# A change to a kernel

A Trainium2 kernel in raw Bass. Each change is traced through the code before it is run; then its result is given, and at the end why.

## The inputs

From the reference program:

~~~python
D_MODEL = 1024
BATCH = 1
SEQ = 256
DEPTH = 1
CTX_LEN = 256
GRID_W = 64
EPS = 1e-6
N_MOD = 6
GDN_HEADS = 8
GDN_HEAD_DIM = 128
GDN_WIDTH = GDN_HEADS * GDN_HEAD_DIM
GDN_CHUNK = 64
CONV_SIZE = 3
GLA_HEADS = 4
GLA_KEY_DIM = D_MODEL // 2
GLA_VALUE_DIM = D_MODEL
GLA_DK = GLA_KEY_DIM // GLA_HEADS
GLA_DV = GLA_VALUE_DIM // GLA_HEADS
GLA_GATE_RANK = 16
GLA_GATE_NORMALIZER = 16.0
GLA_CHUNK = 64
N_EXPERTS = 32
TOP_K = 4
D_EXPERT = D_MODEL
SWIGLU_LIMIT = 7.0
SWIGLU_ALPHA = 1.702
MOE_BLOCK = 128
IN_SPLITS = (GDN_WIDTH, GDN_WIDTH, GDN_WIDTH, GDN_WIDTH, 2 * GDN_HEADS, 2 * GDN_HEADS,
             GLA_KEY_DIM, GLA_KEY_DIM, GLA_VALUE_DIM, GLA_VALUE_DIM, 2 * GLA_GATE_RANK, 2 * D_MODEL)
D_IN = 4 * GDN_WIDTH + 4 * GDN_HEADS + 2 * GLA_KEY_DIM + 2 * GLA_VALUE_DIM + 2 * GLA_GATE_RANK + 2 * D_MODEL
F32 = jnp.float32
_first_inputs = first_inputs
_narrow_inputs = first_inputs
D_MIX = D_MODEL
N_HEADS_A = 8
HEAD_DIM_A = 64
Q_BLOCK = 128
N_HEADS_B = 8
def setup_inputs(seed=0):
    out = dict(first_inputs(seed))
    for name, value in second_inputs(seed + 1).items():
        if name != "x":
            out[name + "_2"] = value
    return out
def setup_inputs(seed=0):
    import zlib
    import numpy as np
    out = dict(_drawn_inputs(seed))
    spreads = {}
    factors = {'q_lat_norm_2': 4.714, 'conv_b_2': 6.953}
    for name, (base, spread) in spreads.items():
        noise = np.random.default_rng([zlib.crc32(name.encode()), seed]).standard_normal(out[name].shape)
        drawn = base * np.exp(spread * noise) if base else spread * noise
        out[name] = __import__('jax').numpy.asarray(drawn.astype(out[name].dtype))
    for name, factor in factors.items():
        out[name] = (out[name] * factor).astype(out[name].dtype)
    return out
~~~

## The kernel

This version passes the check below. Parts that the changes do not touch are left out, as marked.

~~~python
from contextlib import ExitStack
import numpy as np
import concourse.bass as bass
from concourse import mybir
P = 128
D = 1024
KT = D // P
L = 256
NTILE = 2 * L // P
EPS = 1e-6
NMOD = 6
HA = 8
# ... lines 13 to 17 left out
NE = 32
TOPK = 4
EXPERT_RING = 12
SLOTS = 64
LIMIT = 7.0
ALPHA = 1.702
UNIT = 256
FILL = 48
HALF = 4
# ... lines 27 to 31 left out
U32 = mybir.dt.uint32
# ... lines 33 to 35 left out
AX = mybir.AxisListType.X
class Chain:
    def __init__(self, eng, sem, base=0):
        self.eng, self.sem, self.n = eng, sem, base
    def __call__(self, ins, n=1):
        ins.then_inc(self.sem, n)
        self.n += n
        self.eng.wait_ge(self.sem, self.n)
        return ins
# ... lines 45 to 55 left out
    def sb(self, name, shape, dt=F32):
        return self.ctx.enter_context(self.nc.sbuf_tensor(self.stage + name, shape, dt))
    def ps(self, name, shape, dt=F32):
        return self.ctx.enter_context(self.nc.psum_tensor(self.stage + name, shape, dt))
    def sem(self, name):
        self.used.append(self.nc.alloc_semaphore(name=self.stage + name))
        return self.used[-1]
    def sems(self, name, n):
        return [self.sem(f"{name}{i}") for i in range(n)]
def wide(ap, n):
    return ap.rearrange("p (o x) -> p o x", o=1).to_broadcast([ap.shape[0], n, ap.shape[1]])
def deep(ap, n):
    return ap.rearrange("p (x o) -> p x o", o=1).to_broadcast([ap.shape[0], ap.shape[1], n])
NWHOLE = 3 * HB
FILL_AT = {"mix_in": (0, 2), "delta_scan": (2, 16), "linear": (16, 32), "merge": (32, FILL)}
class Filler:
    def __init__(self, s, A, S):
        self.A, self.S = A, S
# ... lines 74 to 76 left out
        self.done, self.copied = s.sem("fill_done"), s.sem("fill_copied")
# ... lines 78 to 113 left out
def mix_in_stage(nc, A, C, S):
# ... lines 115 to 118 left out
    with Scope(nc, "mix_in_") as s:
        wm = s.sb("wm", [P, HEAD - 1, KT, 512])
        ring = s.sb("pj_ring", [P, 2, KT, UNIT])
# ... lines 122 to 127 left out
        ss, rstd = s.sb("ss", [P, NTILE]), s.sb("rstd", [P, NTILE])
# ... lines 129 to 134 left out
        al = s.sb("al", [32, 1])
        x, nx, u, w, r, m, g, bs = (s.sb("gate_" + n, [32, 2 * L]) for n in ("x", "nx", "u", "w", "r", "m", "g", "beta"))
# ... lines 137 to 142 stand in the diff
        junk = S.pq[:].rearrange("p a b -> p (a b)")[:, 0:D]
        pm = [s.ps(f"pm{n}", [P, 512]) for n in range(2)]
        pj = s.ps("pj", [P, 2, 2, 512])
        pc, small = s.ps("pc", [P, 512]), s.ps("small", [P, 512])
        s_cc, s_c, s_z, s_const, s_x, s_gb, s_w, s_w2 = (s.sem("cond_in"), s.sem("cond_silu"), s.sem("cond_zero"), s.sem("tables_in"),
                                                         s.sem("x_in"), s.sem("gate_bias_in"), s.sems("mod_first_in", HEAD),
                                                         s.sems("mod_later_in", 2))
        s_full, s_free = s.sems("pm_full", 2), s.sems("pm_free", 2)
        s_col, s_ss, s_rv, s_rs, s_xn = s.sem("columns"), s.sem("squares"), s.sem("mean_square"), s.sem("rstd"), s.sem("xn")
# ... lines 152 to 157 stand in the diff
        COL_READY = {4: 1, 5: 1, 6: 1, 7: 1, 10: 2, 11: 2}
        SPREAD_READY = {8: "b4", 9: "b5"}
# ... lines 160 to 180 left out
        with nc.Block() as block:
            @block.sync
            def _(sp):
# ... lines 184 to 193 left out
                for n in range(HEAD):
                    sp.dma_start(wm[:, n] if n < HEAD - 1 else first, A.w_mod[:, n * 512:(n + 1) * 512].rearrange("(k p) n -> p k n", p=P)).then_inc(s_w[n], 16)
                    if n == 0:
                        sp.dma_start(xc, A.xall.rearrange("t p d -> p t d")).then_inc(s_x, 16)
                        for dst, src in ((C.const, A.consts), (bcol, A.b_mod_col), (gmix, A.norm_mix_col),
                                         (gffn, A.norm_ffn_col), (sel, A.sel)):
                            sp.dma_start(dst[:], src).then_inc(s_const, 16)
                unit(0)
                unit(1)
                sp.dma_start(cw[:], A.conv_w_col).then_inc(s_cw, 16)
# ... lines 204 to 209 stand in the diff
                sp.dma_start(S.g2, A.b_mod[:, 5 * D:6 * D].to_broadcast([P, D])).then_inc(s_gb, 16)
                unit(2)
# ... lines 212 to 221 left out
                F0, F1 = FILL_AT["mix_in"]
# ... lines 223 to 226 left out
                for d in range(2):
                    sp.dma_start(A.decay_rows[d].rearrange("t h n -> h t n"),
                                 rows[d][8 * d:8 * d + 8].rearrange("h (t n) -> h t n", n=P)).then_inc(s_o, 16)
                    sp.dma_start(A.beta_rows[d].rearrange("t h n -> h t n"),
                                 bs[16 + 8 * d:24 + 8 * d].rearrange("h (t n) -> h t n", n=P)).then_inc(s_o, 16)
                    sp.dma_start(A.decay_ends.rearrange("o (h d t) -> d (o h) t", h=HA, d=2)[d],
                                 ends[8 * d:8 * d + 8, d, :]).then_inc(s_o, 16)
# ... lines 234 to 240 stand in the diff
                    b = see_pm(act, f"u{n}")
# ... lines 242 to 246 left out
                def turned(t):
# ... lines 248 to 251 left out
                def project(n):
# ... lines 253 to 259 left out
                    for j in range(2):
                        t = 2 * unit_at(n) + j
                        dst = S.pq[:, t, :] if latent(n) else S.pkv[:, t - 8, :]
# ... lines 263 to 320 left out
            def _(pe):
# ... lines 322 to 413 left out
                    i.then_inc(s_full[TURN[f"q{n}"][0]], 1)
# ... lines 415 to 420 stand in the diff
                done = {"taps": 0}
                def convolve(n):
# ... lines 423 to 425 left out
                    for dr, dc in TAPS:
                        for j in range(2):
                            t = 2 * unit_at(n) + j
                            out = S.pq[:, t, :] if image_only else S.pkv[:, t - 8, :]
                            for image in ((True,) if image_only or dr else (True, False)):
                                cols = slice(L, 2 * L) if image else slice(0, L)
                                dst = out if image_only else out[:, cols]
# ... lines 433 to 472 left out
                def gates(u0):
                    for n in (u0, u0 + 1):
                        b = see_pm(v, f"b{n}")
                        dst = S.g[:, n // 6, 512 * (n % 2):512 * (n % 2) + 512]
# ... lines 477 to 547 left out
def delta_scan_stage(nc, A, C, S):
# ... lines 549 to 580 left out
    RING = 6
# ... lines 582 to 609 left out
        bank = [s.ps(f"bank{b}", [P, HALF, P]) for b in range(RING)]
        fbank = [s.ps(f"fill_bank{b}", [P, 2 * L]) for b in range(2)]
        full, free = s.sems("bank_full", RING), s.sems("bank_free", RING)
        F0, F1 = FILL_AT["delta_scan"]
        s_in, s_row = s.sem("tables_in"), s.sems("rows_in", 2)
        s_sk, s_sv, s_qs, s_sqk, s_sqq = (s.sem(n) for n in ("k_silu", "v_silu", "q_silu", "k_squared", "q_squared"))
        s_ln, s_rtk, s_rtq, s_nk, s_nq = (s.sem(n) for n in ("logs", "k_roots", "q_roots", "k_normed", "q_normed"))
        s_mk, s_dm = s.sems("mask_added", 2), s.sems("decay_done", 2)
        s_x0, s_z = s.sem("x_start"), s.sem("tl_zeroed")
        s_bs, s_bl, s_sub, s_xs, s_xl = s.sems("m_stored", 2), s.sem("m_in"), s.sems("column", 2), s.sems("x_stored", 2), s.sems("x_in", 2)
# ... lines 620 to 1021 left out
def linear_attention_stage(nc, A, C, S):
# ... lines 1023 to 1028 left out
    F0, F1 = FILL_AT["linear"]
# ... lines 1030 to 1038 left out
    RING = 6
    TURN = {u: (i % RING, i // RING) for i, u in enumerate(USES)}
    with Scope(nc, "linear_") as s:
# ... lines 1042 to 1048 left out
        pick = s.sb("pick", [P, 2, 2, P], I32)
# ... lines 1050 to 1060 left out
        ex = [halves(z[d]) for d in d2]
# ... lines 1062 to 1066 left out
        bank = [s.ps(f"bank{b}", [P, 4, P]) for b in range(RING)]
        fbank = [s.ps(f"fill_bank{b}", [P, 2 * L]) for b in range(2)]
        full, free = s.sems("bank_full", RING), s.sems("bank_free", RING)
        s_in, s_tab, s_x = s.sem("gate_w_in"), s.sem("tables_in"), s.sem("projections_in")
        s_z, s_w, s_ln, s_l, s_gt, s_gc, s_rest, s_gl = (s.sems(n, 2) for n in (
            "z_biased", "exp_abs", "softplus", "log_gate", "tile_sums", "chunk_sums", "exponent", "end_decay"))
        s_ex, s_m = s.sems("exped", 2), s.sems("scaled", 2)
# ... lines 1074 to 1092 left out
        with nc.Block() as block:
            @block.sync
            def _(sp):
                sp.dma_start(wg[:], A.gate_w).then_inc(s_in, 16)
                sp.dma_start(bg[:], A.gate_b).then_inc(s_in, 16)
                sp.dma_start(gv[:], A.fill_whole[NH:].rearrange("c p n -> p c n")).then_inc(s_x, 16)
                sp.dma_start(sm[:], A.scan_masks[:, 0:2]).then_inc(s_tab, 16)
                sp.dma_start(smc[:], A.scan_masks[:, 2:4, L:2 * L]).then_inc(s_tab, 16)
                sp.dma_start(gq[:], A.fill_latent[0:NH].rearrange("c p n -> p c n")).then_inc(s_x, 16)
                sp.dma_start(gk[:], A.fill_whole[0:NH].rearrange("c p n -> p c n")).then_inc(s_x, 16)
                sp.dma_start(pick[:], A.pick_masks).then_inc(s_tab, 16)
                for f in range(F0, F1):
                    if f >= F0 + 2:
                        fills.store(sp, f - 2)
                    fills.load(sp, f + 2)
                for f in range(F1 - 2, F1):
                    fills.store(sp, f)
                fills.all_stored(sp, F1)
            @block.gpsimd
            def _(g):
                for d in d2:
                    m = g.memset(at[d][:], 0.0)
                m.then_inc(s_zero, 1)
# ... lines 1116 to 1248 left out
            def _(v):
# ... lines 1250 to 1316 left out
                for d in d2:
                    for c in range(2):
                        for t in range(2):
# ... lines 1320 to 1322 left out
                            v.copy_predicated(at[d][:, t], wide(pick[:, d, c, :], NH), b[:]).then_inc(freesem(("att", d, t, c)), 1)
                for d in d2:
# ... lines 1325 to 1349 stand in the diff
                sp.dma_start(gain[:], A.head_gains).then_inc(s_in, 16)
                sp.dma_start(pz[:, 0:HA], A.fill_latent[HB:HB + HA].rearrange("c p n -> p c n")).then_inc(s_in, 16)
# ... lines 1352 to 1359 left out
                sp.dma_start(pz[:, HA:2 * HA], A.fill_latent[HB + HA:HB + 2 * HA].rearrange("c p n -> p c n")).then_inc(s_in, 16)
                S.fill.load(sp, F0 + 5)
                weights(1, 0)
                S.fill.load(sp, F0 + 6)
# ... lines 1364 to 1376 stand in the diff
                keep(F0)
                keep(F0 + 1)
                for n, (r, first, width) in enumerate(((ra, 0, P), (rb, 4, 2 * P))):
                    act.wait_ge(s_ss, n + 1)
# ... lines 1381 to 1385 left out
                    act.activation(r[:], r[:], ACT.Exp, scale=-0.5).then_inc(s_rt, 1)
                act.wait_ge(s_in, 48)
                act.activation(pz[:, 0:16, :], pz[:, 0:16, :], ACT.Silu).then_inc(s_sil, 1)
                for f in range(F0 + 2, F1):
# ... lines 1390 to 1401 stand in the diff
                fill = lambda f: S.fill.multiply(pe, f, fbank(f))
                fill(F0)
                fill(F0 + 1)
                pe.wait_ge(s_sq, 1)
# ... lines 1406 to 1414 left out
                m.then_inc(s_ss, 1)
                for f in range(F0 + 2, F0 + 6):
# ... lines 1417 to 1429 stand in the diff
                                          src[:, k, :], start=(k == 0), stop=(k == KT - 1))
                    m.then_inc(s_pa, 1)
                pe.wait_ge(s_wo, 16)
                pe.wait_ge(s_y, 1)
                for t in range(2):
                    for h in range(2):
# ... lines 1436 to 1438 left out
                        m.then_inc(s_t, 1)
                for t in range(2):
                    pe.wait_ge(s_h, 1 + t)
                    for k in range(KT):
# ... lines 1443 to 1448 stand in the diff
                v.tensor_tensor(sqb[:], S.ob[:], S.ob[:], ALU.mult).then_inc(s_sqb, 1)
                v.wait_ge(s_in, 48)
                v.wait_ge(s_rt, 1)
# ... lines 1452 to 1463 stand in the diff
                    m = v.tensor_tensor(y[:, 2 * b:2 * b + 2, :], bank[b][:], pz[:, 16 + 2 * b:18 + 2 * b, :], ALU.mult)
                link(m)
                v.wait_ge(s_pa, 2)
                for b in range(4):
                    m = v.tensor_tensor(sq[:, 2 * b:2 * b + 2, :], bank[4 + b][:], pz[:, 24 + 2 * b:26 + 2 * b, :], ALU.mult)
# ... lines 1469 to 1475 stand in the diff
                        link(v.tensor_tensor(S.xn[:, t, c], bank[2 * t + h][:].rearrange("p a n -> p (a n)"),
# ... lines 1477 to 1599 stand in the diff
        src = A.w_gu[bass.ds(e, 1), n * P:(n + 1) * P, :].rearrange("e p n -> (e p) n")
    else:
        m = n - KT
        src = A.w_down[bass.ds(e, 1), 2 * m * P:2 * (m + 1) * P, :].rearrange("e (a p) n -> p (e a) n", p=P)
        dst = dst.rearrange("p (a n) -> p a n", a=2)
    sp.dma_start(dst, src).then_inc(S.landed[n], 16)
def expert_stage(nc, A, C, S):
    RING = EXPERT_RING
# ... lines 1608 to 1611 left out
    with Scope(nc, "expert_") as s:
        bsel = s.sb("bsel", [3 * NE, 2 * SLOTS], BF16)
        iota, shift, pick, bparts = S.slot, S.shift, S.pick, S.bparts
        sel = s.sb("sel", [P, 2, 2, SLOTS])
        selw = s.sb("selw", [P, 2, 3, SLOTS])
        put = S.put[:].rearrange("p (e h x) n -> p e h (x n)", e=2, h=2)[:, :, :, 0:L]
# ... lines 1618 to 1624 left out
        landed, ring = S.landed, S.ring
# ... lines 1626 to 1634 left out
        def passes(eng, body):
            count = eng.value_load(S.count[0:1, 0:1], min_val=0, max_val=L)
# ... lines 1637 to 1639 left out
        with nc.Block() as block:
            @block.sync
            def _(sp):
# ... lines 1643 to 1653 left out
                count = sp.value_load(S.count[0:1, 0:1], min_val=0, max_val=L)
# ... lines 1655 to 1658 left out
            def _(g):
                g.sem_inc(s_used, RING)
                g.sem_inc(s_ac, 2)
                def body(p):
                    with g.Fori(0, PAIRS) as i:
                        it = p * PAIRS + i
                        for j in range(2):
                            g.wait_ge(s_used, it * PER + (1 if j == 0 else RING))
                            g.tensor_copy(bsel[:, j * SLOTS:(j + 1) * SLOTS],
                                          pick[:, bass.ds(i * (2 * SLOTS) + j * SLOTS, SLOTS)]).then_inc(s_bs, 1)
                passes(g, body)
# ... lines 1670 to 1819 left out
        junk = s.sb("junk", [P, D])
        ss, rstd = s.sb("ss", [P, 2]), s.sb("rstd", [P, 2])
        s_in, s_v, s_a = s.sem("in"), s.sem("chain"), s.sem("act")
        with nc.Block() as block:
            @block.sync
            def _(sp):
                sp.dma_start(gf[:], A.final_norm_g.to_broadcast([P, D])).then_inc(s_in, 16)
            @block.scalar
            def _(act):
                for t in range(2):
                    act.wait_ge(s_v, 3 + t)
                    act.activation(junk[:], S.x[:, t, :], ACT.Square, accum_out=ss[:, t:t + 1]).then_inc(s_a, 1)
                    act.wait_ge(s_a, t + 1)
                act.wait_ge(s_v, 6)
                act.activation(rstd[:], ss[:], ACT.Sqrt).then_inc(s_a, 1)
            @block.vector
            def _(v):
                link = Chain(v, s_v)
                for t in range(2):
                    link(v.tensor_tensor(S.acc[:, t, :], S.acc[:, t, :], S.g2, ALU.mult))
                for t in range(2):
                    link(v.tensor_tensor(S.x[:, t, :], S.x[:, t, :], S.acc[:, t, :], ALU.add))
                v.wait_ge(s_a, 2)
                link(v.tensor_scalar(ss[:], ss[:], 1.0 / D, EPS, ALU.mult, ALU.add))
                link(v.reciprocal(ss[:], ss[:]))
                v.wait_ge(s_a, 3)
                v.wait_ge(s_in, 16)
                for t in range(2):
                    v.scalar_tensor_tensor(S.g[:, t, :], S.x[:, t, :], rstd[:, t:t + 1], gf[:], ALU.mult, ALU.mult)
H2 = 8
HD = 64
NOPE, ROPE = 64, 32
QL, KVL = 384, 256
WA = H2 * HD
# ... lines 1854 to 1861 left out
        s_in, s_w = s.sem("in"), s.sems("w_in", 3)
        stat, rstd, junk = s.sb("stat", [P, 12]), s.sb("rstd", [P, 12]), s.sb("junk", [P, D])
# ... lines 1864 to 1872 left out
                def _(sp):
                    sp.dma_start(gcol[:], A.gains2_col).then_inc(s_in, 16)
                    for u, (c, n) in enumerate(COLS):
                        if u >= 3:
                            sp.wait_ge(s_p, 2 * (u - 2))
                        sp.dma_start(wi[:, u % 3, :, 0:n], A.w_in_2[:, c:c + n]
                                     .rearrange("(k p) n -> p k n", p=P)).then_inc(s_w[u % 3], 16)
                @block.scalar
                def _(act):
                    for t in range(2):
                        act.activation(junk[:], S.x[:, t, :], ACT.Square, accum_out=stat[:, t:t + 1]).then_inc(s_a, 1)
                        act.wait_ge(s_a, t + 1)
                    act.wait_ge(s_v, 2)
                    act.activation(rstd[:, 0:2], stat[:, 0:2], ACT.Sqrt).then_inc(s_a, 1)
                    for u, (c, n) in enumerate(COLS):
                        for t in range(2):
                            b = 2 * u + t
                            act.wait_ge(s_p, b + 1)
                            act.activation(proj[:, t, c:c + n], pj[b % 4][:, 0:n], ACT.Copy).then_inc(s_c, 1)
# ... lines 1892 to 1932 left out
        bias = s.sb("bias", [P, H2, 2, L])
        wo = s.sb("wo", [P, KT, D])
        gpost = s.sb("gpost", [P, D])
        s_wo = s.sem("wo_in")
# ... lines 1937 to 1950 left out
                def _(sp):
                    sp.dma_start(wuq[:], A.w_uq.rearrange("(k p) n -> p k n", p=P)).then_inc(s_in, 16)
                    sp.dma_start(wukv[:], A.w_ukv.rearrange("(k p) n -> p k n", p=P)).then_inc(s_in, 16)
                    sp.dma_start(rope[:], A.rope).then_inc(s_in, 16)
                    sp.dma_start(bias[:], A.key_bias).then_inc(s_wo, 16)
                    sp.dma_start(wo[:], A.w_o.rearrange("(k p) n -> p k n", p=P)).then_inc(s_wo, 16)
                    sp.dma_start(gpost[:], A.norm_mix_post.to_broadcast([P, D])).then_inc(s_wo, 16)
                @block.gpsimd
                def _(g):
                    g.memset(qz[:], 0.0).then_inc(s_z, 1)
# ... lines 1961 to 2251 left out
        stat, rstd, junk = s.sb("stat", [P, 4]), s.sb("rstd", [P, 4]), s.sb("junk", [P, D])
# ... lines 2253 to 2260 left out
        py = [s.ps(f"py{n}", [P, 512]) for n in range(4)]
# ... lines 2262 to 2266 left out
        (s_in, s_a, s_v, s_t, s_h, s_k, s_z, s_y, s_c, s_out) = (s.sem(n) for n in (
            "in", "act", "chain", "turned", "hT_done", "taps", "zeroed", "down_done", "y_copied", "out"))
        with nc.Block() as block:
            @block.sync
            def _(sp):
                sp.dma_start(gcol[:], A.norm_ffn_pre_col).then_inc(s_in, 16)
                sp.dma_start(cw[:], A.conv_2_col).then_inc(s_in, 16)
                sp.dma_start(gpost[:], A.norm_ffn_post.to_broadcast([P, D])).then_inc(s_in, 16)
                with sp.Fori(0, FT // 2) as i:
                    for z in range(2):
                        sp.wait_ge(up[z], i + 1)
                        sp.dma_start(wu[:, z], A.w_up_units[bass.ds(i * 2 + z, 1)]
                                     .rearrange("u p k n -> p (u k) n")).then_inc(u_in[z], 16)
                        sp.wait_ge(d_free[z], i + 1)
                        sp.dma_start(wd[:, z, :], A.w_down_2[bass.ds(i * (2 * P) + z * P, P), :]).then_inc(d_in[z], 16)
                for t in range(2):
                    sp.wait_ge(s_v, 8 + 2 * t)
                    sp.dma_start(out[0, t * P:(t + 1) * P, :], y[:, t, :]).then_inc(s_out, 16)
                sp.wait_ge(s_out, 32)
            @block.gpsimd
            def _(g):
                for z in range(2):
                    g.sem_inc(up[z], 1)
                    g.sem_inc(d_free[z], 1)
                g.memset(zero[:], 0.0).then_inc(s_z, 1)
# ... lines 2292 to 2400 left out
def build(nc, A, out):
    with Scope(nc) as s:
        C, S = Bag(), Bag()
        C.const = s.sb("const", [P, 2, P])
        C.ident, C.ones = C.const[:, 0, :], C.const[:, 1, :]
        C.eps = s.sb("eps", [P, 1])
        S.a2, S.b2 = s.sb("a2", [P, KT]), s.sb("b2", [P, KT])
        S.g = s.sb("gates", [P, 2, D])
        S.g1, S.g2 = S.g[:, 0, :], S.g[:, 1, :]
        with Scope(nc) as mix:
# ... lines 2411 to 2419 left out
            S.ob = mix.sb("ob", [P, HB * 2, L])
# ... lines 2421 to 2427 stand in the diff
            S.pick = S.fill.w[:].rearrange("p a k n -> p (a k n)")[0:3 * NE]
            S.slot, S.shift = mix.sb("slot_number", [P, SLOTS]), mix.sb("pass_start", [P, L // SLOTS])
# ... lines 2430 to 2436 stand in the diff
        attend_stage(nc, A, C, S)
        feed_forward_stage(nc, A, C, S, out)
def layouts(x):
# ... lines 2440 to 2444 left out
    part = lambda i: w_in[:, cuts[i]:cuts[i + 1]]
    cols = np.concatenate([part(0), part(1), part(2)], axis=1)
# ... lines 2447 to 2449 left out
    a = {
# ... lines 2451 to 2458 left out
        "w_fill": f(np.concatenate([whole, latent], axis=0)),
        "w_small": f(np.concatenate([part(5), part(4), part(10)], axis=1).reshape(KT, P, 64).transpose(1, 0, 2)),
        "conv_w_col": f(x["conv_w"][0].reshape(9, 24, P).transpose(2, 1, 0)),
# ... lines 2462 to 2468 stand in the diff
                                        col(x["out_norm_a_2"], 4), col(x["out_norm_b_2"], 4)], axis=1)),
# ... lines 2470 to 2482 left out
def tables():
    i = np.arange(P)
    f = lambda a: np.ascontiguousarray(a, dtype=np.float32)
    tri = np.zeros((P, 2, P))
# ... lines 2487 to 2490 left out
    pick = np.zeros((P, 2, 2, P), np.int32)
# ... lines 2492 to 2500 left out
    count = (abs(q - k) <= 64).astype(np.float64) + ((q - k) % 4 == 0) + ((q - k) % 16 == 0)
# ... lines 2502 to 2518 left out
def kernel(**inputs):
# ... lines 2520 to 2523 left out
    A = Bag()
    for name, a in arrays.items():
        A.__dict__[name] = nc.dram_tensor("in_" + name, a.shape, mybir.dt.from_np(a.dtype), kind="ExternalInput").ap()
    A.fill_whole = nc.dram_tensor("fill_whole", (3 * HB, P, 2 * L), F32).ap()
    A.fill_latent = nc.dram_tensor("fill_latent", (HB + 2 * HA, P, L), F32).ap()
# ... lines 2529 to 2534 stand in the diff
    build(nc, A, out)
    r = _run(nc, [{"in_" + n: a for n, a in arrays.items()}], core_ids=[0])
    return r.results[0]["out"]
~~~

## The check

Each version is built for the chip and then run in the instruction-level simulator with its race detector on. The run must end, and the outputs must be finite and agree with the reference within bounds. A version can fail by a data race, a semaphore race, a deadlock, NaN or inf, wrong values, a read of memory that it has not written, or a refusal by the build. The simulator fills memory that was never written with NaN and refuses most reads of bytes that still belong to an earlier tile.

## Change 1, to the kernel above

~~~diff
--- before.py
+++ after.py
@@ -137,6 +137,7 @@
         rows = [s.sb(f"rows{d}", [32, 2 * L]) for d in range(2)]
         dd = [s.sb(f"rest{d}", [32, 2 * L]) for d in range(2)]
         ends = s.sb("ends", [32, 2, NTILE])
+        bias, back, parts = s.sb("bias", [P, 768]), s.sb("bias_back", [P, 768]), s.sb("bias_parts", [P, 3, 768], BF16)
         quant = s.sb("quant", [P, 2, 2 * L])
         xc = S.pkv[:, 0:8, :].rearrange("p a b -> p (a b)").rearrange("p (t d) -> p t d", t=NTILE)
         first = S.pkv[:, 8:16, :]
@@ -152,6 +153,7 @@
         s_tr, s_xt, s_ab, s_ht = s.sem("x_turned"), s.sem("x_copied"), s.sem("affine"), s.sem("hT_done")
         s_pw, s_pf, s_pe, s_k = s.sems("pj_in", 2), s.sems("pj_full", 2), s.sems("pj_copied", 2), s.sem("taps")
         s_sw, s_cw, s_gi, s_sp, s_sx = s.sem("small_in"), s.sem("conv_w_in"), s.sem("gate_in"), s.sem("small_done"), s.sem("small_copied")
+        s_bi, s_bs = s.sem("bias_in"), s.sem("bias_split")
         s_v, s_a, s_o, s_sel = s.sem("gate_chain"), s.sem("gate_act"), s.sem("rows_out"), s.sem("selected")
         USES = ["u0", "u1", "u2", "u3", "u4", "u5", "b4", "b5", "u6", "u7", "u8", "u9", "u10", "u11", "b10", "b11", "q0", "q1"]
         TURN = {k: (i % 2, i // 2) for i, k in enumerate(USES)}
@@ -204,6 +206,7 @@
                 sp.dma_start(ws[:], A.w_small).then_inc(s_sw, 16)
                 sp.dma_start(sm[:], A.scan_masks[0:32, 0:2]).then_inc(s_gi, 16)
                 sp.dma_start(gcol[:], A.gate_cols).then_inc(s_gi, 16)
+                sp.dma_start(bias[:], A.bias_blocks).then_inc(s_bi, 16)
                 later(4)
                 later(5)
                 sp.dma_start(S.g1, A.b_mod[:, 2 * D:3 * D].to_broadcast([P, D])).then_inc(s_gb, 16)
@@ -234,7 +237,9 @@
                 for f in range(F0, F1):
                     S.fill.store(sp, f)
                     S.fill.load(sp, f + 2)
-                sp.wait_ge(s_o, 96)
+                sp.wait_ge(s_bs, 7)
+                sp.dma_start(A.bias_split.rearrange("n p c -> p n c"), parts[:]).then_inc(s_o, 16)
+                sp.wait_ge(s_o, 112)
             @block.scalar
             def _(act):
                 def mod_row(n):
@@ -415,6 +420,15 @@
                 project(11)
                 for f, b in enumerate((small, pc)):
                     S.fill.multiply(pe, f, b)
+            @block.gpsimd
+            def _(g):
+                link = Chain(g, s_bs)
+                g.wait_ge(s_bi, 16)
+                for n in range(3):
+                    link(g.tensor_copy(parts[:, n, :], bias[:]))
+                    if n < 2:
+                        link(g.tensor_copy(back[:], parts[:, n, :]))
+                        link(g.tensor_tensor(bias[:], bias[:], back[:], ALU.subtract))
             @block.vector
             def _(v):
                 link = Chain(v, s_v)
@@ -1325,25 +1339,38 @@
                     for t in range(2):
                         copied(v, ("att", d, t, 1))
                 v.tensor_tensor(at[0][:], at[0][:], at[1][:], ALU.add).then_inc(s_sum, 1)
-def merge_stage(nc, A, C, S):
+def merge_route_stage(nc, A, C, S):
     with Scope(nc, "merge_") as s:
-        pz = s.sb("pz", [P, 4 * HA, L])
-        w, s_w = [s.sb(f"w{n}", [P, KT, D]) for n in range(2)], s.sems("branch_weights_in", 2)
+        block_of = lambda n: S.ring[:, n:n + 4, :].rearrange("p a b -> p (a b)")
+        pz = block_of(0).rearrange("p (c n) -> p c n", n=L)
+        w, s_w = [block_of(4 + 4 * n).rearrange("p (k n) -> p k n", k=KT) for n in range(2)], s.sems("branch_weights_in", 2)
         sq = S.xn[:].rearrange("p a (b n) -> p (a b) n", n=L)
         sqb = S.h2T
         ra, rb = s.sb("ra", [P, HA, L]), s.sb("rb", [P, HB, L])
+        y, junk = ra, rb[:].rearrange("p h n -> p (h n)")
         gain = s.sb("gain", [P, 3])
-        y = s.sb("y", [P, HA, L])
-        junk = s.sb("junk", [P, D])
-        ss, rstd = s.sb("ss", [P, 2]), s.sb("rstd", [P, 2])
+        ss, rstd, warm = s.sb("ss", [P, 2]), s.sb("rstd", [P, 2]), s.sb("warm", [P, 1])
+        spare = S.fill.o[:].rearrange("p a n -> p (a n)")
+        wr = spare[:, 0:KT * NE].rearrange("p (k n) -> p k n", k=KT)
+        wrb = spare[:, KT * NE:2 * KT * NE].rearrange("p (k n) -> p k n", k=KT)
+        tri = spare[:, 2 * KT * NE:2 * KT * NE + P]
+        br, iota = s.sb("br", [P, NE]), s.sb("iota", [P, NE])
+        lg, top, idx = s.sb("lg", [P, 2, NE]), s.sb("top", [P, 2, 8]), s.sb("idx", [P, 2, 8], U32)
+        idf = s.sb("idf", [P, 2, 8])
+        ex, tot, nmax = s.sb("ex", [P, 2, TOPK]), s.sb("tot", [P, 2]), s.sb("nmax", [P, 2])
+        one = s.sb("one", [P, 2, TOPK, NE])
+        most = s.sb("most", [P, 1])
         bank = [s.ps(f"bank{b}", [P, 2, L]) for b in range(8)]
-        (s_in, s_wo, s_x, s_sq, s_ss, s_v, s_rt, s_sil, s_ya, s_pa, s_t, s_y, s_z, s_xs, s_n, s_tr, s_h, s_ln, s_sqb) = (
-            s.sem(n) for n in ("in", "wo_in", "x_in", "squared", "sums", "chain", "rooted", "silu", "gated",
-                               "branch", "mixed", "y_done", "out_done", "x_squares", "norm", "turned", "h_done",
-                               "logs_done",
-                               "linear_squared"))
+        (s_in, s_pz, s_wo, s_x, s_sq, s_ss, s_v, s_rt, s_sil, s_ya, s_pa, s_t, s_y, s_z, s_xs, s_n, s_rs, s_tr, s_h, s_xt, s_xta, s_ln, s_sqb) = (
+            s.sem(n) for n in ("in", "branch_gates_in", "wo_in", "x_in", "squared", "sums", "chain", "rooted", "silu", "gated",
+                               "branch", "mixed", "y_done", "out_done", "x_squares", "norm", "rstd_done", "turned", "h_done",
+                               "x_copied", "x_copied_high", "logs_done", "linear_squared"))
+        s_rw, s_tab, s_wa, s_rb, s_br, s_l, s_e, s_p, s_r, s_m = (s.sem(n) for n in (
+            "router_w_in", "tables_in", "router_w_scaled", "shift_done", "shift_added", "logits", "exped", "placed", "route", "mask_done"))
         F0, F1 = FILL_AT["merge"]
         fbank = lambda f: bank[6 + f % 2][:].rearrange("p a n -> p (a n)")
+        pl, shift = bank[0][:, :, 0:NE], bank[5][:, 0, 0:NE]
+        pp = bank[1][:].rearrange("p a n -> p (a n)")[:, 0:3 * NE].rearrange("p (a n) -> p a n", a=3)
         with nc.Block() as block:
             @block.sync
             def _(sp):
@@ -1364,13 +1391,39 @@
                 weights(1, 1)
                 S.fill.load(sp, F0 + 7)
                 sp.dma_start(S.x[:], A.xall[2:4].rearrange("t p d -> p t d")).then_inc(s_x, 16)
+                sp.dma_start(wr, A.w_router.rearrange("(k p) n -> p k n", p=P)).then_inc(s_rw, 16)
+                sp.dma_start(br[:], A.b_router.to_broadcast([P, NE])).then_inc(s_rw, 16)
+                sp.dma_start(tri, A.before_mask).then_inc(s_tab, 16)
+                sp.dma_start(iota[:], A.iota[:, 0:NE]).then_inc(s_tab, 16)
+                sp.dma_start(S.slot[:], A.iota[:, 0:SLOTS]).then_inc(s_tab, 16)
+                sp.dma_start(S.shift[:], A.pass_start).then_inc(s_tab, 16)
+                for n in range(3):
+                    sp.dma_start(S.bparts[n * NE:(n + 1) * NE].rearrange("e (b c) -> e b c", b=4),
+                                 A.bias_split[n].rearrange("(b e) c -> e b c", b=4)).then_inc(s_tab, 16)
                 for f in range(F0 + 8, F1):
                     S.fill.load(sp, f)
                 sp.wait_ge(s_pa, 1)
-                sp.dma_start(w[0][:], A.w_out.rearrange("(k p) n -> p k n", p=P)).then_inc(s_wo, 16)
+                sp.dma_start(w[0], A.w_out.rearrange("(k p) n -> p k n", p=P)).then_inc(s_wo, 16)
+                sp.wait_ge(S.fill.done, F1)
+                sp.dma_start(S.pick, A.bias_pick).then_inc(s_tab, 16)
+                sp.wait_ge(s_pa, 2)
+                for n in range(8, 12):
+                    load_expert_unit(sp, A, S, 0, n)
+                sp.wait_ge(s_y, 1)
+                for n in range(4):
+                    load_expert_unit(sp, A, S, 0, n)
+                sp.wait_ge(s_t, 4)
+                for n in range(4, 8):
+                    load_expert_unit(sp, A, S, 0, n)
+                sp.wait_ge(s_tab, 128)
             @block.gpsimd
             def _(g):
                 g.tensor_tensor(sq[:], S.oa[:], S.oa[:], ALU.mult).then_inc(s_sq, 1)
+                for b in (S.wgt, S.mask, S.pos, S.posp):
+                    g.memset(b[:], 0.0).then_inc(s_m, 1)
+                g.wait_ge(s_pa, 2)
+                g.memset(S.put[:], 0.0)
+                g.memset(S.acc, 0.0)
             @block.scalar
             def _(act):
                 keep = lambda f: S.fill.keep(act, f, fbank(f), pz[:, 2 * HA + f - F0, :])
@@ -1390,12 +1443,22 @@
                     keep(f)
                 act.wait_ge(S.fill.copied, F1)
                 act.activation(pz[:, 16:32, :], pz[:, 16:32, :], ACT.Sigmoid).then_inc(s_sil, 1)
+                act.activation(warm[:], C.eps[:], ACT.Sqrt)
                 for t in range(2):
                     act.wait_ge(s_z, t + 1)
-                    act.activation(junk[:], S.x[:, t, :], ACT.Square, accum_out=ss[:, t:t + 1]).then_inc(s_xs, 1)
-                    act.wait_ge(s_xs, t + 1)
-                act.wait_ge(s_n, 2)
-                act.activation(rstd[:], ss[:], ACT.Sqrt).then_inc(s_n, 1)
+                    act.activation(junk, S.x[:, t, :], ACT.Square, accum_out=ss[:, t:t + 1]).then_inc(s_xs, 1)
+                    act.wait_ge(s_n, 2 * t + 2)
+                    act.activation(rstd[:, t:t + 1], ss[:, t:t + 1], ACT.Sqrt).then_inc(s_rs, 1)
+                for t in range(2):
+                    act.wait_ge(s_tr, t + 1)
+                    act.activation(S.h2T[:, 4:8, t * P:(t + 1) * P], bank[5 + 2 * t][:].rearrange("p a n -> p (a n)")
+                                   .rearrange("p (k n) -> p k n", k=4), ACT.Copy).then_inc(s_xta, 1)
+                act.activation(warm[:], C.eps[:], ACT.Exp)
+                act.wait_ge(s_r, 5)
+                for t in range(2):
+                    m = act.activation(ex[:, t, :], top[:, t, 0:TOPK], ACT.Exp, bias=nmax[:, t:t + 1],
+                                       accum_out=tot[:, t:t + 1])
+                m.then_inc(s_e, 1)
             @block.tensor
             def _(pe):
                 flat = lambda b: bank[b][:].rearrange("p a n -> p (a n)")
@@ -1417,13 +1480,17 @@
                     fill(f)
                 for n, src in enumerate((S.oa, S.ob)):
                     if n == 1:
+                        pe.wait_ge(s_rt, 2)
+                        pe.wait_ge(s_wa, 1)
+                        for k in range(KT):
+                            m = pe.matmul(shift, C.ones, wrb[:, k, :], start=(k == 0), stop=(k == KT - 1))
+                        m.then_inc(s_rb, 1)
                         for f in range(F0 + 6, F1):
                             fill(f)
                         pe.wait_ge(S.fill.copied, F1)
+                        pe.wait_ge(s_br, 1)
                     pe.wait_ge(s_w[n], 32)
                     pe.wait_ge(s_ya, n + 1)
-                    if n == 1:
-                        pe.wait_ge(s_rt, 2)
                     for o in range(KT):
                         for k in range(KT):
                             m = pe.matmul(bank[4 * n + o // 2][:, o % 2, :], w[n][:, k, o * P:(o + 1) * P],
@@ -1443,6 +1510,19 @@
                         b = 4 + 2 * t + k // 4
                         m = pe.transpose(flat(b)[:, (k % 4) * P:(k % 4 + 1) * P], S.xn[:, t, k * P:(k + 1) * P], C.ident)
                     m.then_inc(s_tr, 1)
+                for t in range(2):
+                    pe.wait_ge(s_xt, t + 1)
+                    pe.wait_ge(s_xta, t + 1)
+                    for k in range(KT):
+                        m = pe.matmul(pl[:, t, :], S.h2T[:, k, t * P:(t + 1) * P], wr[:, k, :],
+                                      start=(k == 0), stop=(k == KT - 1))
+                m.then_inc(s_l, 1)
+                pe.wait_ge(s_r, 7)
+                pe.matmul(pp[:, 0, :], tri, S.mask[:, 0, 0:NE], start=True, stop=True)
+                pe.matmul(pp[:, 1, :], C.ones, S.mask[:, 0, 0:NE], start=True, stop=False)
+                pe.matmul(pp[:, 1, :], tri, S.mask[:, 1, 0:NE], start=False, stop=True)
+                pe.matmul(pp[:, 2, :], C.ones, S.mask[:, 0, 0:NE], start=True, stop=False)
+                pe.matmul(pp[:, 2, :], C.ones, S.mask[:, 1, 0:NE], start=False, stop=True).then_inc(s_p, 1)
             @block.vector
             def _(v):
                 link = Chain(v, s_v)
@@ -1452,12 +1532,18 @@
                 v.wait_ge(s_sil, 1)
                 link(v.scalar_tensor_tensor(S.oa[:], S.oa[:], gain[:, 0:1], ra[:], ALU.mult, ALU.mult))
                 v.tensor_tensor(S.oa[:], S.oa[:], pz[:, 0:HA, :], ALU.mult).then_inc(s_ya, 1)
+                v.wait_ge(s_rw, 32)
+                v.tensor_tensor(wrb, wr, deep(S.b2[:], NE), ALU.mult).then_inc(s_wa, 1)
                 v.wait_ge(s_rt, 2)
                 for c in range(HA):
                     m = v.scalar_tensor_tensor(S.ob[:, c, :], S.ob[:, c, :], gain[:, 1 + c % 2:2 + c % 2],
                                                rb[:, c // 2, :], ALU.mult, ALU.mult)
                 link(m)
                 v.tensor_tensor(S.ob[:], S.ob[:], pz[:, HA:2 * HA, :], ALU.mult).then_inc(s_ya, 1)
+                v.wait_ge(s_wa, 1)
+                v.tensor_tensor(wr, wr, deep(S.a2[:], NE), ALU.mult).then_inc(s_wa, 1)
+                v.wait_ge(s_rb, 1)
+                v.tensor_tensor(br[:], shift, br[:], ALU.add).then_inc(s_br, 1)
                 v.wait_ge(s_pa, 1)
                 v.wait_ge(s_sil, 2)
                 for b in range(4):
@@ -1469,7 +1555,7 @@
                 link(m)
                 v.tensor_tensor(y[:], y[:], sq[:], ALU.add).then_inc(s_y, 1)
                 v.wait_ge(s_x, 16)
-                for t in range(2):
+                def update(t):
                     for h in range(2):
                         c = slice(512 * h, 512 * h + 512)
                         v.wait_ge(s_t, 2 * t + h + 1)
@@ -1477,123 +1563,54 @@
                                              S.g1[:, c], ALU.mult))
                         m = v.tensor_tensor(S.x[:, t, c], S.x[:, t, c], S.xn[:, t, c], ALU.add)
                     m.then_inc(s_z, 1)
-                v.wait_ge(s_xs, 2)
-                v.tensor_scalar(ss[:], ss[:], 1.0 / D, EPS, ALU.mult, ALU.add).then_inc(s_n, 1)
-                v.wait_ge(s_n, 1)
-                v.reciprocal(ss[:], ss[:]).then_inc(s_n, 1)
-                v.wait_ge(s_n, 3)
-                for t in range(2):
+                def spread_of(t):
+                    v.wait_ge(s_xs, t + 1)
+                    v.tensor_scalar(ss[:, t:t + 1], ss[:, t:t + 1], 1.0 / D, EPS, ALU.mult, ALU.add).then_inc(s_n, 1)
+                    v.wait_ge(s_n, 2 * t + 1)
+                    v.reciprocal(ss[:, t:t + 1], ss[:, t:t + 1]).then_inc(s_n, 1)
+                def normed(t):
+                    v.wait_ge(s_rs, t + 1)
                     v.tensor_scalar(S.xn[:, t, :], S.x[:, t, :], rstd[:, t:t + 1], None, ALU.mult).then_inc(s_h, 1)
+                update(0)
+                spread_of(0)
+                update(1)
+                normed(0)
+                spread_of(1)
+                normed(1)
                 for t in range(2):
                     v.wait_ge(s_tr, t + 1)
-                    for k in range(KT):
-                        v.tensor_scalar(S.h2T[:, k, t * P:(t + 1) * P],
-                                        bank[4 + 2 * t + k // 4][:].rearrange("p a n -> p (a n)")
-                                        [:, (k % 4) * P:(k % 4 + 1) * P],
-                                        S.a2[:, k:k + 1], S.b2[:, k:k + 1], ALU.mult, ALU.add)
-def router_stage(nc, A, C, S):
-    with Scope(nc, "router_") as s:
-        spare = S.fill.o[:].rearrange("p a n -> p (a n)")
-        wr = spare[:, 0:KT * NE].rearrange("p (k n) -> p k n", k=KT)
-        tri = spare[:, KT * NE:KT * NE + P]
-        br, iota = s.sb("br", [P, NE]), s.sb("iota", [P, NE])
-        lg = s.sb("lg", [P, 2, NE])
-        top = s.sb("top", [P, 2, 8])
-        idx = s.sb("idx", [P, 2, 8], U32)
-        idf = s.sb("idf", [P, 2, 8])
-        ex, tot, nmax = s.sb("ex", [P, 2, TOPK]), s.sb("tot", [P, 2]), s.sb("nmax", [P, 2])
-        one = s.sb("one", [P, 2, NE])
-        most = s.sb("most", [P, 1])
-        pl = s.ps("pl", [P, 2, NE])
-        pp = s.ps("pp", [P, 3, NE])
-        bias, back = s.sb("bias", [NE, 3 * D]), s.sb("back", [NE, 3 * D])
-        s_in, s_l, s_v, s_e, s_p, s_bd, s_bg, s_small, s_db, s_gb = (s.sem(n) for n in (
-            "in", "logits", "chain", "exped", "placed", "later_bias_in", "first_bias_in", "small_in", "later_parts", "first_parts"))
-        def split_bias(eng, sem, cols):
-            link = Chain(eng, sem)
-            for n in range(3):
-                part = S.bparts[n * NE:(n + 1) * NE, cols]
-                link(eng.tensor_copy(part, bias[:, cols]))
-                if n < 2:
-                    link(eng.tensor_copy(back[:, cols], part))
-                    link(eng.tensor_tensor(bias[:, cols], bias[:, cols], back[:, cols], ALU.subtract))
-        with nc.Block() as block:
-            @block.sync
-            def _(sp):
-                sp.dma_start(wr, A.w_router.rearrange("(k p) n -> p k n", p=P)).then_inc(s_in, 16)
-                sp.dma_start(br[:], A.b_router.to_broadcast([P, NE])).then_inc(s_in, 16)
-                sp.dma_start(tri, A.before_mask).then_inc(s_in, 16)
-                sp.dma_start(iota[:], A.iota[:, 0:NE]).then_inc(s_in, 16)
-                sp.dma_start(bias[:, 2 * D:3 * D], A.b_down).then_inc(s_bd, 16)
-                sp.dma_start(bias[:, D:2 * D], A.b_gu[:, D:2 * D]).then_inc(s_bd, 16)
-                sp.dma_start(bias[:, 0:D], A.b_gu[:, 0:D]).then_inc(s_bg, 16)
-                sp.dma_start(S.pick[:], A.bias_pick).then_inc(s_small, 16)
-                sp.dma_start(S.slot[:], A.iota[:, 0:SLOTS]).then_inc(s_small, 16)
-                sp.dma_start(S.shift[:], A.pass_start).then_inc(s_small, 16)
-                for n in range(EXPERT_RING):
-                    load_expert_unit(sp, A, S, 0, n)
-                sp.wait_ge(s_small, 48)
-            @block.gpsimd
-            def _(g):
-                g.wait_ge(s_bg, 16)
-                split_bias(g, s_gb, slice(0, D))
-                g.memset(S.put[:], 0.0)
-                g.memset(S.acc, 0.0)
-            @block.tensor
-            def _(pe):
-                pe.wait_ge(s_in, 64)
+                    v.tensor_copy(S.h2T[:, 0:4, t * P:(t + 1) * P], bank[4 + 2 * t][:].rearrange("p a n -> p (a n)")
+                                  .rearrange("p (k n) -> p k n", k=4)).then_inc(s_xt, 1)
+                route = Chain(v, s_r)
+                v.wait_ge(s_m, 4)
+                v.wait_ge(s_tab, 128)
+                v.wait_ge(s_br, 1)
+                v.wait_ge(s_l, 1)
+                route(v.tensor_tensor(lg[:], pl, wide(br[:], 2), ALU.add))
                 for t in range(2):
-                    for k in range(KT):
-                        m = pe.matmul(pl[:, t, :], S.h2T[:, k, t * P:(t + 1) * P], wr[:, k, :],
-                                      start=(k == 0), stop=(k == KT - 1))
-                m.then_inc(s_l, 1)
-                pe.wait_ge(s_v, PLACE_AT)
-                pe.matmul(pp[:, 0, :], tri, S.mask[:, 0, 0:NE], start=True, stop=True)
-                pe.matmul(pp[:, 1, :], C.ones, S.mask[:, 0, 0:NE], start=True, stop=False)
-                pe.matmul(pp[:, 1, :], tri, S.mask[:, 1, 0:NE], start=False, stop=True)
-                pe.matmul(pp[:, 2, :], C.ones, S.mask[:, 0, 0:NE], start=True, stop=False)
-                pe.matmul(pp[:, 2, :], C.ones, S.mask[:, 1, 0:NE], start=False, stop=True).then_inc(s_p, 1)
-            @block.scalar
-            def _(act):
-                act.wait_ge(s_v, 12)
+                    m = v.max(top[:, t, :], lg[:, t, :])
+                route(m)
                 for t in range(2):
-                    m = act.activation(ex[:, t, :], top[:, t, 0:TOPK], ACT.Exp, bias=nmax[:, t:t + 1],
-                                       accum_out=tot[:, t:t + 1])
-                m.then_inc(s_e, 1)
-            @block.vector
-            def _(v):
-                link = Chain(v, s_v)
-                v.wait_ge(s_bd, 32)
-                split_bias(v, s_db, slice(D, 3 * D))
-                v.wait_ge(s_in, 64)
-                v.wait_ge(s_l, 1)
-                link(v.tensor_tensor(lg[:], pl[:], wide(br[:], 2), ALU.add))
-                for t in range(2):
-                    link(v.max(top[:, t, :], lg[:, t, :]))
-                    link(v.max_index(idx[:, t, :], top[:, t, :], lg[:, t, :]))
-                link(v.tensor_copy(idf[:], idx[:]))
-                link(v.tensor_scalar(nmax[:], top[:, :, 0], -1.0, None, ALU.mult))
-                for b in (S.wgt, S.mask, S.pos):
-                    link(v.memset(b[:], 0.0))
-                link(v.memset(one[:], 0.0))
-                link(v.tensor_copy(S.posp[:], S.pos[:]))
+                    m = v.max_index(idx[:, t, :], top[:, t, :], lg[:, t, :])
+                route(m)
+                route(v.tensor_scalar(nmax[:], top[:, :, 0], -1.0, None, ALU.mult))
+                route(v.tensor_copy(idf[:], idx[:]))
+                route(v.tensor_tensor(one[:], iota[:].rearrange("p (a b n) -> p a b n", a=1, b=1).to_broadcast([P, 2, TOPK, NE]),
+                                      idf[:, :, 0:TOPK].rearrange("p t (r o) -> p t r o", o=1).to_broadcast([P, 2, TOPK, NE]),
+                                      ALU.is_equal))
+                route(v.tensor_reduce(S.mask[:, :, 0:NE], one[:].rearrange("p t r n -> p t n r"), AX, ALU.add))
                 v.wait_ge(s_e, 1)
-                link(v.reciprocal(tot[:], tot[:]))
-                for t in range(2):
-                    link(v.tensor_scalar(ex[:, t, :], ex[:, t, :], tot[:, t:t + 1], None, ALU.mult))
-                for r in range(TOPK):
-                    for t in range(2):
-                        for dst, val in ((S.wgt, ex[:, t, r:r + 1]), (S.mask, 1.0)):
-                            link(v.tensor_scalar(one[:, t, :], iota[:], idf[:, t, r:r + 1], val,
-                                                 ALU.is_equal, ALU.mult))
-                            link(v.tensor_tensor(dst[:, t, 0:NE], dst[:, t, 0:NE], one[:, t, :], ALU.add))
-                assert link.n == PLACE_AT
+                route(v.reciprocal(tot[:], tot[:]))
+                route(v.tensor_tensor(ex[:], ex[:], deep(tot[:], TOPK), ALU.mult))
+                route(v.tensor_tensor(one[:], one[:], ex[:].rearrange("p t (r o) -> p t r o", o=1)
+                                      .to_broadcast([P, 2, TOPK, NE]), ALU.mult))
+                route(v.tensor_reduce(S.wgt[:, :, 0:NE], one[:].rearrange("p t r n -> p t n r"), AX, ALU.add))
                 v.wait_ge(s_p, 1)
-                link(v.tensor_copy(S.pos[:, :, 0:NE], pp[:, 0:2, :]))
-                link(v.tensor_copy(S.posp[:], S.pos[:]))
-                link(v.tensor_reduce(most[:], pp[:, 2, :], AX, ALU.max))
-                link(v.tensor_copy(S.count[:], most[:]))
-PLACE_AT = 12 + 1 + 2 + TOPK * 2 * 2 * 2
+                v.tensor_reduce(most[:], pp[:, 2, :], AX, ALU.max).then_inc(s_r, 1)
+                v.tensor_copy(S.pos[:, :, 0:NE], pp[:, 0:2, :])
+                v.tensor_copy(S.posp[:, :, 0:NE], pp[:, 0:2, :])
+                v.wait_ge(s_r, 12)
+                v.tensor_copy(S.count[:], most[:])
 def load_expert_unit(sp, A, S, e, n):
     dst = S.ring[:, n, :]
     if n < KT:
@@ -2421,7 +2438,6 @@
             linear_attention_stage(nc, A, C, S)
             S.x, S.xn, S.h2T = (mix.sb(n, [P, 2, D]) for n in ("x", "xn", "h2T"))
             S.h2T = S.h2T[:].rearrange("p a (b n) -> p (a b) n", n=L)
-            merge_stage(nc, A, C, S)
             S.wgt, S.mask, S.pos, S.posp = (mix.sb(n, [P, 2, NE + 2]) for n in ("wgt", "mask", "pos", "posp"))
             S.count = mix.sb("count", [P, 1], I32)
             S.ring, S.landed = mix.sb("expert_ring", [P, EXPERT_RING, 2 * D]), mix.sems("expert_landed", EXPERT_RING)
@@ -2430,7 +2446,7 @@
             S.bparts = mix.sb("bias_parts", [3 * NE, 3 * D], BF16)
             S.acc = S.oa[:].rearrange("p (a b) n -> p a (b n)", a=2)
             S.put, S.work = S.ob, S.hT[:].rearrange("p k n -> p (k n)")
-            router_stage(nc, A, C, S)
+            merge_route_stage(nc, A, C, S)
             expert_stage(nc, A, C, S)
             close_first_stage(nc, A, C, S)
         S.x = S.g
@@ -2462,7 +2478,9 @@
         "w_out_a": f(x["w_out_a"][0]), "w_out_b": f(x["w_out_b"][0]), "w_out": f(x["w_out"][0]),
         "head_gains": f(np.concatenate([col(x["gdn_norm_g"], 1), col(x["gla_norm_g"], 2)], axis=1)),
         "w_router": f(x["w_router"][0]), "b_router": f(x["b_router"]),
-        "w_gu": f(x["w_gu"][0]), "b_gu": f(x["b_gu"][0]), "w_down": f(x["w_down"][0]), "b_down": f(x["b_down"][0]),
+        "w_gu": f(x["w_gu"][0]), "w_down": f(x["w_down"][0]),
+        "bias_blocks": f(np.concatenate([x["b_gu"][0], x["b_down"][0]], axis=1).reshape(NE, 4, 768).transpose(1, 0, 2)
+                         .reshape(P, 768)),
         "final_norm_g": f(x["final_norm_g"][None]),
         "w_in_2": f(x["w_in_2"][0]), "w_uq": f(x["w_uq_2"][0]), "w_ukv": f(x["w_ukv_2"][0]), "w_o": f(x["w_o_2"][0]),
         "gains2_col": f(np.concatenate([col(x["norm_mix_pre_2"], KT), col(x["q_lat_norm_2"], 3), col(x["kv_lat_norm_2"], 2),
@@ -2529,6 +2547,7 @@
     A.decay_rows = nc.dram_tensor("decay_rows", (2, NTILE, HA, P), F32).ap()
     A.beta_rows = nc.dram_tensor("beta_rows", (2, NTILE, HA, P), F32).ap()
     A.decay_ends = nc.dram_tensor("decay_ends", (1, HA * 2 * NTILE), F32).ap()
+    A.bias_split = nc.dram_tensor("bias_split", (3, P, 768), BF16).ap()
     A.block_m, A.block_tt, A.block_t = (nc.dram_tensor(n, (2, P, BLK * BLK), F32).ap()
                                         for n in ("block_m", "block_tt", "block_t"))
     out = nc.dram_tensor("out", (1, L, D), F32, kind="ExternalOutput").ap()
~~~

### Trace

1. Hunks in order.
   - mix_in: SBUF `bias`, `back`, `parts`; semaphores `s_bi`, `s_bs`; a load of `A.bias_blocks`; a gpsimd split; a store to `A.bias_split`; `s_o` target 96 to 112.
   - merge becomes `merge_route_stage`: `pz` and `w` alias `S.ring`, `y` aliases `ra`, `junk` aliases `rb`; router tensors are added; `wr`, `wrb`, `tri` lie in `S.fill.o`; `shift` is in bank 5, `pl` in bank 0, `pp` in bank 1.
   - sync: router tables, `bparts`, `S.pick`, expert loads. gpsimd: memsets. scalar: per-tile root, half the h2T copies, Exp. tensor: shift, logits, placement.
   - vector: scaled router weights, per-tile norm, vectorised routing. `router_stage` and `PLACE_AT` go.
   - build: call moved after the `mix.sb` lines; host: `bias_blocks` replaces `b_gu`, `b_down`; DRAM `bias_split`.

2. Bias layout. The host concatenates 2048 + 1024 = 3072 columns, splits as (32, 4, 768) and transposes to rows (b e). Reading back uses `"(b e) c -> e b c"`, b=4, into `"e (b c) -> e b c"`, so expert e regains columns b*768+c. Rows n*32+e are the ones the old split filled. `parts` is [P,3,768] BF16 and the DRAM tensor is BF16, so no DMA cast occurs on the sync queue.

3. The gpsimd chain counts 3 (n=0), 3 (n=1), 1 (n=2) = 7, matching `sp.wait_ge(s_bs, 7)`. Each op waits for its predecessor through Chain, so `back` and `bias` carry no same-engine hazard. Six earlier stores give 96, plus 16 is 112. The sync engine waits for it before the stage ends, so `bias_split` has landed before merge reads it.

4. Space. mix_in grows by 3072 + 3072 + 4608 = 10752 B per partition. `HEAD` and many tensors are left out, so the total cannot be formed. In merge, `S.ring` is 12*2048*4 = 98304 B, exactly the old `pz` (32 KiB) plus two `w` (64 KiB). The removed router `bias`, `back` took 24 KiB alongside the same ring, while `ra`, `rb` take about 12 KiB, so the new stage is no larger than the old router apart from small tensors.

5. Does an expert load overwrite live ring data? Units 8-11 cover `w[1]`; `wait_ge(s_pa, 2)` follows the last matmul reading it. Units 0-3 cover `pz`; `wait_ge(s_y, 1)` follows both vector products through `link(m)`. Units 4-7 cover `w[0]`, reloaded with `w_out`; `wait_ge(s_t, 4)` follows its last matmul. All three are ordered by consumers' completion.

6. Is `S.pick` written over live filler weights? It aliases `S.fill.w`. `sp.wait_ge(S.fill.done, F1)` precedes it; the Filler body is left out, but the name and its use give one count per multiply. For this wait PE must reach `for f in range(F0 + 6, F1)`, now behind `s_rt` 2 and `s_wa` 1. `s_wa` 1 needs `s_rw` 32, whose two DMAs are issued before the loads of F0+8 onward, so a blocked later load cannot hold them. `s_rt` 2 comes from ACT before Silu and needs only early sums. No cycle.

7. `S.fill.o` holds `wr`, `wrb`, `tri`: 640 floats. The linear stage ends with `fills.all_stored(sp, F1)`, and merge's keep writes into `pz`, so the buffer is idle.

8. Shift. Bank 5 held rb's sums; ACT's Ln reads them before the Exp that raises `s_rt` to 2, and PE waits for that. PE then sums `wrb` with `C.ones`, and vector reads `shift` after `s_rb`. The branch matmul for n=1 overwrites bank 5, but `pe.wait_ge(s_br, 1)` stands in front. Vector reaches that read without needing n=1: `s_ya` 2, `s_wa`, then `s_rb`. The reads of bank 5 run beside fills in 6 and 7, different banks.

9. `wr` is scaled by a2 in place. `v.wait_ge(s_wa, 1)` puts it after the read for `wrb`. PE later reads `wr` behind `s_xt`, a later vector increment; the Trainium skill gives VectorE a strict FIFO, and `s_br`, also later on vector, was awaited too. Algebra: (xn*a2 + b2)·wr = xn·(a2 wr) + sum(b2 wr), and br gains the second term. Equal to the old logits up to rounding.

10. h2T no longer holds the affine. Would the expert stage need it? Its reading lines are left out. Its printed `sel` is [P,2,2,SLOTS], token on the partition, which fits a gather from `S.xn` by matmul; `S.a2`, `S.b2` outlive the stage. No printed line reads h2T there, so no failure can be shown.

11. Per-tile norm. t=0: Square gives `s_xs` 1; vector makes `s_n` 1, waits 1, then 2; ACT waits 2 and gives `s_rs` 1. t=1: `s_xs` 2, `s_n` 3, wait 3, then 4; ACT waits 4, `s_rs` 2. `normed(0)` stands after `update(1)` but before `spread_of(1)`, and ACT's first root precedes its wait for `s_z` 2, so nothing stalls. Could `junk` race between Squares? The `s_n` wait depends on the former `s_xs`, replacing the removed wait. `rb` is last read for `S.ob`, before `s_z`. The two `warm` writes are separated by the same round trips.

12. `y` is `ra`: vector's read for `S.oa` is linked before it is overwritten. `normed` overwrites xn after the adds that read it, ordered by `s_xs`.

13. Transposes put t=0 in banks 4, 5 and t=1 in 6, 7. Vector copies 4 and 6, ACT 5 and 7, each after `s_tr`; PE waits for both `s_xt` and `s_xta`. At most one engine is in a bank. `pl` reuses bank 0 after update(0) read it; its two groups run one after the other, so the second start, which the Trainium skill says clears bits and not data, leaves the first result. `pp` in bank 1 is likewise free, with closed groups in sequence.

14. Route counts: lg 1, max 2, index 3, nmax 4, idf 5, one 6, mask 7, reciprocal 8, ex 9, product 10, wgt 11, most 12. ACT waits 5 and reads `top`, `nmax`; PE waits 7 and reads `mask`; the last wait is 12. `one` is [P,2,4,32] with three free dims; the reduction reads them as t, n, r and sums over r into [P,2,32]. Each of `lg` and the shift addition has one PSUM input.

15. Tables: tri, iota, slot, shift, three bparts and pick are 8*16 = 128; `s_rw` is 32. `tri` reaches PE through vector's wait and `s_r` 7. `s_m` 4 covers the zero columns of wgt, mask, pos, posp. `put` (`S.ob`) and `acc` (`S.oa`) are cleared after `s_pa` 2, past their last readers. posp's columns 0:NE come from `pp` just as pos does, so the old copy is matched.

16. Forecast: no fault follows from the printed lines. The riskiest access is the expert DMA into ring slots that still served as `pz` and `w`, closed by `sp.wait_ge(s_y, 1)`, `s_t` 4 and `s_pa` 2. What remains is mix_in's unseen space and the unseen reader of h2T. The change is expected to pass.

Verdict before the run: it passes the check (chance of passing: 80 in 100).

### Result

The version passed the check. It also gave the right result on a Trainium2 chip.

## Why change 1 passed

A near version failed with a semaphore race:

~~~text
SemaphoreRace: DVE (I-4835) increments semaphore 139:merge_x_copied from 2 to 3 and is not ordered after PE (I-4740)'s wait for it >= 2, which can be met by Activation (I-4360) (incremented it to 2) and also by this update: on hardware the wait may pass after either.
~~~

From that version to this one:

~~~diff
--- before.py
+++ after.py
@@ -1362,8 +1362,8 @@
         most = s.sb("most", [P, 1])
         bank = [s.ps(f"bank{b}", [P, 2, L]) for b in range(8)]
-        (s_in, s_pz, s_wo, s_x, s_sq, s_ss, s_v, s_rt, s_sil, s_ya, s_pa, s_t, s_y, s_z, s_xs, s_n, s_rs, s_tr, s_h, s_xt, s_ln, s_sqb) = (
+        (s_in, s_pz, s_wo, s_x, s_sq, s_ss, s_v, s_rt, s_sil, s_ya, s_pa, s_t, s_y, s_z, s_xs, s_n, s_rs, s_tr, s_h, s_xt, s_xta, s_ln, s_sqb) = (
             s.sem(n) for n in ("in", "branch_gates_in", "wo_in", "x_in", "squared", "sums", "chain", "rooted", "silu", "gated",
                                "branch", "mixed", "y_done", "out_done", "x_squares", "norm", "rstd_done", "turned", "h_done",
-                               "x_copied", "logs_done", "linear_squared"))
+                               "x_copied", "x_copied_high", "logs_done", "linear_squared"))
         s_rw, s_tab, s_wa, s_rb, s_br, s_l, s_e, s_p, s_r, s_m = (s.sem(n) for n in (
             "router_w_in", "tables_in", "router_w_scaled", "shift_done", "shift_added", "logits", "exped", "placed", "route", "mask_done"))
@@ -1453,5 +1453,5 @@
                     act.wait_ge(s_tr, t + 1)
                     act.activation(S.h2T[:, 4:8, t * P:(t + 1) * P], bank[5 + 2 * t][:].rearrange("p a n -> p (a n)")
-                                   .rearrange("p (k n) -> p k n", k=4), ACT.Copy).then_inc(s_xt, 1)
+                                   .rearrange("p (k n) -> p k n", k=4), ACT.Copy).then_inc(s_xta, 1)
                 act.activation(warm[:], C.eps[:], ACT.Exp)
                 act.wait_ge(s_r, 5)
@@ -1512,5 +1512,6 @@
                     m.then_inc(s_tr, 1)
                 for t in range(2):
-                    pe.wait_ge(s_xt, 2 * t + 2)
+                    pe.wait_ge(s_xt, t + 1)
+                    pe.wait_ge(s_xta, t + 1)
                     for k in range(KT):
                         m = pe.matmul(pl[:, t, :], S.h2T[:, k, t * P:(t + 1) * P], wr[:, k, :],
~~~

The place that could most easily have broken is the split copy of `S.h2T`. For each t, DVE copies k 0 to 3 from bank `4 + 2 * t`, and Activation copies k 4 to 7 from bank `5 + 2 * t`. PE needs both halves of token tile t before the `pl` matmuls.

The near version counted both engines on `s_xt`, and PE waited `pe.wait_ge(s_xt, 2 * t + 2)`. For t=0 the wait for 2 was meant to see one DVE and one Activation increment. The message has Activation (I-4360) bringing `merge_x_copied` to 2 and DVE (I-4835) bringing it to 3, not ordered after PE (I-4740)'s wait. Both DVE copies wait only for `s_tr`, so on another schedule they alone could make 2 and PE would read Activation's half unwritten (not run).

The passing version sends Activation's increments to `s_xta` and waits `pe.wait_ge(s_xt, t + 1)` and `pe.wait_ge(s_xta, t + 1)`. Each semaphore has one producer queue, which the Trainium skill calls strict FIFO, so t + 1 can only mean tiles 0 to t are copied. The deciding rule, that an increment which a wait does not count, but by which it can also be met, must be ordered after that wait or after the increments it counts, comes from the check and the message.

The trace in hindsight. Step 13 comes closest to the deciding place: it records that PE "waits for both `s_xt` and `s_xta`", but does not ask why two semaphores are needed, and step 16 names the expert loads as riskiest instead. Its closing lines for those loads, `s_pa` 2, `s_y` 1 and `s_t` 4, recount correctly, as do 112 for `s_o`, 128 for `s_tab` and 12 for `s_r`.

Step 4's mix_in space and step 10's unseen expert reader of `S.h2T` were open; the result settles that the space suffices and the output stays within bounds. Steps 6, 7 and 8 partly rested on left-out Filler and Ln lines.

To carry over. When a change splits one producer loop between two engines, check that a consumer's per-tile wait does not count both on one semaphore if one engine can run ahead a tile; a semaphore per engine with a wait on each closes this.
